# A change to a kernel

A Trainium2 kernel in raw Bass. Each change is traced through the code before it is run; then its result is given, and at the end why.

## The inputs

From the reference program:

~~~python
D_MODEL = 1024
BATCH = 1
SEQ = 512
DEPTH = 1
N_MEM = 256
XATTN_HEADS = 4
XATTN_HEAD_DIM = D_MODEL // XATTN_HEADS
D_FF = 2816
GLA_HEADS = 4
GLA_DK = 64
GLA_DV = 128
GLA_KEY_W = GLA_HEADS * GLA_DK
GLA_VAL_W = GLA_HEADS * GLA_DV
GATE_RANK = 16
GATE_TAU = 16.0
CHUNK = 64
CONV_W = 512
CONV_K = 3
D_MIX = GLA_VAL_W + CONV_W
EPS = 1e-6
IN_SPLITS = (GLA_KEY_W, GLA_KEY_W, GLA_VAL_W, GLA_VAL_W, GATE_RANK, GATE_RANK,
             CONV_W, CONV_W, CONV_W)
D_IN = sum(IN_SPLITS)
DEPTH_2 = 2
N_MIXERS = 2
N_META = 16
N_HEADS = 16
QK_NOPE_DIM = 64
QK_ROPE_DIM = 32
QK_HEAD_DIM = QK_NOPE_DIM + QK_ROPE_DIM
V_HEAD_DIM = 64
Q_LORA_RANK = 384
KV_LORA_RANK = 256
ROPE_THETA = 10000.0
Q_BLOCK = 128
POOL_WINDOWS = (2, 4, 8, 16)
N_POOL_GROUPS = len(POOL_WINDOWS)
POOL_GROUP_DIM = D_MODEL // N_POOL_GROUPS
CONV_WIDTH = 3
NORM_EPS = 1e-6
N_MLA_LAYERS = len(range(0, DEPTH_2, N_MIXERS))
N_POOL_LAYERS = DEPTH_2 - N_MLA_LAYERS
_drawn_inputs = setup_inputs
def setup_inputs(seed=0):
    out = dict(first_inputs(seed))
    for name, value in second_inputs(seed + 1).items():
        if name != "x":
            out[name + "_2"] = value
    return out
def setup_inputs(seed=0):
    import zlib
    import numpy as np
    out = dict(_drawn_inputs(seed))
    spreads = {}
    factors = {'ffn1_norm': 3.031,
     'gla_norm': 5.481,
     'conv_b': 3.444,
     'xattn_norm': 8.0,
     'mem_norm': 7.861,
     'ffn2_norm': 5.431,
     'ffn_conv_b_2': 5.291}
    for name, (base, spread) in spreads.items():
        noise = np.random.default_rng([zlib.crc32(name.encode()), seed]).standard_normal(out[name].shape)
        drawn = base * np.exp(spread * noise) if base else spread * noise
        out[name] = __import__('jax').numpy.asarray(drawn.astype(out[name].dtype))
    for name, factor in factors.items():
        out[name] = (out[name] * factor).astype(out[name].dtype)
    return out
~~~

## The kernel

This version passes the check below. Parts that the changes do not touch are left out, as marked.

~~~python
from contextlib import ExitStack
import numpy as np
import concourse.bass as bass
from concourse import mybir
F32 = mybir.dt.float32
F32R = mybir.dt.float32r
U32 = mybir.dt.uint32
ALU = mybir.AluOpType
ACT = mybir.ActivationFunctionType
AX = mybir.AxisListType
P = 128
D = 1024
# ... lines 13 to 32 left out
MH, NOPE, ROPE, VD = 16, 64, 32, 64
# ... lines 34 to 93 left out
    def wait(self, eng, key):
        eng.wait_ge(self.sem, self.order[key])
# ... lines 96 to 99 left out
class Seven:
    def __init__(self, n, nt, f0, inv, index, last, x_form):
        self.n, self.nt, self.f0, self.inv, self.index = n, nt, f0, inv, index
# ... lines 103 to 119 left out
def program(nc, ctx, A, out):
# ... lines 121 to 147 left out
    def column(name, index, tile, n=1):
        for g, group in enumerate(GROUP_ROWS):
            at = 0
            for nm, ix, rows in group:
                if nm == name and ix == index:
# ... lines 153 to 294 left out
    PS = [ctx.enter_context(nc.psum_tensor(f"PS{i}", [P, 2, 512], F32)) for i in range(4)]
# ... lines 296 to 342 left out
    pe_m = Signal(sem("pe_m"))
    job_summed = Signal(sem("job_summed"))
    job_read = Signal(sem("job_read"))
    act_m = Signal(sem("act_m"))
    dve_m = Signal(sem("dve_m"))
# ... lines 348 to 425 left out
    for p in range(MH // 2):
# ... lines 427 to 456 left out
    O_OUT = PHASE["mla"] + 6 + 3 * MH // 4
# ... lines 458 to 475 left out
        at = PHASE[name] + 2 * SEVEN_PARTS[0][1] + KD
# ... lines 477 to 490 left out
    def slot_free(act, n):
# ... lines 492 to 511 left out
        elif O_OUT + 5 <= n < O_OUT + KD:
            pe_m.wait(act, ("s", MH - 1, 1))
        elif PHASE["cffn0"] <= n < PHASE["cffn0"] + 4:
            pe_m.wait(act, ("pv", len(SEQ) // 2 - 1))
# ... lines 516 to 656 left out
    def psv(pair, blk):
        return PS[pair][:, 0, :] if blk == 1 else PS[pair][:, :, 0:width(blk) // 2]
# ... lines 659 to 666 left out
        at = LAST_AT if blk == 3 else 0
# ... lines 668 to 702 left out
    def outs_of(pair, blk):
        return [(PS[pair][:, c, 0:w], c0, w) for c, c0, w in chunks(blk)]
    def pe_norm(pe, s, pair, blk):
        pe.wait_ge(acc_done, KD * s + KD)
        for ps, c, w in outs_of(pair, blk):
            ins = nc.tensor.matmul(ps, ones, acc[:, c:c + w], start=True, stop=True)
        return ins
    def pe_square(pe, s, pair, blk, k):
        pe.wait_ge(sq_done, KD * s + k + 1)
        for ps, c, w in outs_of(pair, blk):
# ... lines 713 to 785 left out
    def dve_norm(dve, link, s, pair, blk, rc=0):
# ... lines 787 to 791 left out
        if rc:
            link(nc.vector.tensor_scalar(ms[:, w:w + rc], PS[pair][:, 1, 0:rc], 1.0 / D, EPS, ALU.mult, ALU.add))
        total = PS[3][:, 1, :] if s == S_FFN1 else psv(pair, blk)
# ... lines 795 to 798 left out
    def gain_of(name, index):
        return lambda m: column(name, index, m)
# ... lines 801 to 807 left out
    def row_loads():
        loads = []
        for g, group in enumerate(GROUP_ROWS):
            at = 0
            for name, index, n in group:
                v = A[name]
                for ix in ((index,) if isinstance(index, int) else index or ()):
# ... lines 815 to 938 left out
    def pe_last_rows(pe, n, pi, f0, nt):
        def turn_x(t, pair):
            for k in range(KD):
                ins = nc.tensor.transpose(PS[pair][:, k // 4, (k % 4) * P:(k % 4 + 1) * P],
# ... lines 943 to 1469 left out
    def act_out(act):
# ... lines 1471 to 1478 left out
        def x_rows(t, pair):
            turned.wait(act, ("x_out", t))
            act_end.inc(nc.scalar.activation(by_half(out_tok[:, t, :]), PS[pair][:, :, :], ACT.Copy), ("x_out", t))
# ... lines 1482 to 1562 left out
    def pe_mixer(pe):
# ... lines 1564 to 1638 left out
        def output(h, beside=None):
# ... lines 1640 to 1643 left out
            for t in range(4):
# ... lines 1645 to 1654 left out
                if t < 3 and beside:
                    tiles(beside[0], [beside[1] + t])
# ... lines 1657 to 1682 left out
        for at in range(KD):
# ... lines 1684 to 1763 left out
    def act_mixer(act):
# ... lines 1765 to 1839 left out
        act_out_units(act, n + W_OUT, S_XAT, beside=lambda m: act_memory(act, m))
    def act_out_units(act, n, s, d=None, gain=None, beside=None):
        for m in range(KD):
# ... lines 1843 to 1847 left out
            if beside:
                beside(m)
    def dve_out_units(dve, n, s, d=None, gain=None, beside=None):
        for m in range(KD):
# ... lines 1852 to 1856 left out
            if beside:
                beside(m)
    def dve_mixer(dve, link):
# ... lines 1860 to 1973 left out
        def lower(h):
            src = o_gla[:, h % 2, :] if h < 4 else cv[:, h - 4, :]
            dve.wait_ge(x_hi, KD * D_MIXO + MIXO_ORDER.index(h) + 1)
# ... lines 1977 to 1980 left out
        def normed(h):
            act_mix.wait(dve, ("osd", h))
            newton(link, OSD[h], OMS[h], rt[:, 0:S1], OSD[h])
            if h >= 2:
                dve.wait_ge(x_lo, KD * D_MIXO + MIXO_ORDER.index(h - 2) + 1)
# ... lines 1986 to 2019 left out
        dve_out_units(dve, n + W_OUT, S_XAT, beside=lambda m: dve_memory(dve, link, m))
# ... lines 2021 to 2036 left out
    def pe_xat(pe):
# ... lines 2038 to 2084 left out
        def beside(x):
# ... lines 2086 to 2092 left out
        def query(j):
            def ready(k):
                if j == 0:
                    pe.wait_ge(x_lo, KD * D_XAT + k + 1)
                if j >= 2 and k == KD // 2:
                    beside(2 * (j - 2))
# ... lines 2099 to 2104 left out
            if j >= 2:
                beside(2 * (j - 2) + 1)
# ... lines 2107 to 2250 left out
        if static(m) and m == 0:
            dve.wait_ge(meta_hi, 1)
            nc.vector.tensor_tensor(XLO[:, :, 0:META], meta_t[:, :, :], XHI[:, :, 0:META].bitcast(F32),
                                    ALU.subtract).then_inc(meta_lo, 1)
        dve.wait_ge(x_hi, m + (KD * D_MLA + 1))
        nc.vector.scalar_tensor_tensor(XLO[:, m, META:S2], xt(m, 1), fin_gain(m), XHI[:, m, META:S2].bitcast(F32), ALU.mult,
                                       ALU.subtract).then_inc(x_lo, 1)
        dve_acc(dve, S_FIN, m, j, S1)
    def act_fin(act):
        for k in range(KD):
            if k == KD // 2:
                hi_to(act, PHASE["mla"] + 2)
            act.wait_ge(acc_done, KD * S_MLA + k - 1)
            nc.scalar.activation(sq[:, k % 2, 0:S1], xt(k, 1), ACT.Square, scale=G_FIN(k)).then_inc(sq_done, 1)
        hi_to(act, PHASE["mla"] + 3)
        act.wait_ge(norm_ms, S_MLA + 1)
        act_rsqrt(act, sd[:, 0:S2], ms[:, 0:S2]).then_inc(norm_sd, 2)
    def dve_fin(dve, link):
        dve.wait_ge(norm_sum, len([x for x in range(S_FIN + 1) if x not in PE_SUMMED]))
        fin_sum = PS[(PHASE["mla"] + 2) % 4][:, 0, :]
        nc.vector.tensor_scalar(fin_ms, fin_sum, 1.0 / D, EPS, ALU.mult, ALU.add).then_inc(norm_ms, 1)
        link(nc.vector.memset(ms[:, 0:META], EPS))
        nc.vector.tensor_copy(acc[:, 0:META], meta_sq[:, :])
        dve.wait_ge(norm_ms, S_FIN + 1)
        link(nc.vector.tensor_scalar(ms[:, META:S2], fin_ms, EPS, None, ALU.mult))
        for k in range(KD):
            dve.wait_ge(sq_done, KD * S_MLA + k + 1)
            to = acc[:, META:S2]
            if k == 0:
                nc.vector.tensor_copy(to, sq[:, 0, 0:S1]).then_inc(acc_done, 1)
            else:
                dve.wait_ge(acc_done, KD * S_MLA + k)
                nc.vector.tensor_tensor(to, to, sq[:, k % 2, 0:S1], ALU.add).then_inc(acc_done, 1)
        dve.wait_ge(norm_sum, len([x for x in range(S_MLA + 1) if x not in PE_SUMMED]))
        nc.vector.scalar_tensor_tensor(two(ms[:, 0:S2]), psv((PHASE["mla"] + 3) % 4, 2), 1.0 / D, two(ms[:, 0:S2]), ALU.mult,
                                       ALU.add).then_inc(norm_ms, 1)
        dve.wait_ge(norm_sd, S_MLA + 1)
        newton(link, rn[:, 0:S2], ms[:, 0:S2], rt[:, 0:S2], sd[:, 0:S2])
    FIN_X_AT = {14: 0, 24: 1, 34: 2, 44: 3, 54: 4, 64: 5, 70: 6, 74: 7}
    def dve_fin_x(dve, link, x):
        if x == 5:
            dve.wait_ge(fin_sd, 1)
            newton(link, fin_rn[:, :], fin_ms, rt[:, 0:S1], fin_rn[:, :])
        if x in FIN_X_AT:
            k = FIN_X_AT[x]
            link(nc.vector.scalar_tensor_tensor(xt(k, 1), xt(k, 1), G_FIN(k), fin_rn[:, :], ALU.mult, ALU.mult))
    ITEMS = (4, 2, 1, 3, 0)
    KEYS = {j: META + P * j for j in range(5)}
    QROW = {j: max(META + P * (j - 1), 0) for j in range(5)}
    OFF = {}
    for j in ITEMS:
        OFF[j] = sum((i + 1) * P for i in ITEMS[:ITEMS.index(j)])
    WIDE = PS[0][:, :, :].rearrange("p b c -> p (b c)")
    TURN = PS[2][:, :, :].rearrange("p b c -> p (b c)")
    PLACE = {4: WIDE[:, 0:528], 2: WIDE[:, 528:800], 1: WIDE[:, 800:944], 3: PS[1][:, 0, 0:400], 0: PS[1][:, 0, 400:416]}
    GROUPS = ((4, 2, 1), (3, 0))
    NI = len(ITEMS)
    PAIRS = MH // 2
    SEQ = [(2 * p + a, j) for p in range(PAIRS) for j in ITEMS for a in range(2)]
    def group_of(j):
        return 0 if j in GROUPS[0] else 1
    class Job:
        def __init__(self, unit, kind, at, last):
            self.unit, self.kind, self.at, self.last = unit, kind, at, last
    def kv_jobs(t):
        at = [("k", (a, c)) for a in range(2) for c in range(2)] + [("v", (0, 1)), ("v", (2, 3)), ("v", (4,))]
        return [Job(3 * t + 1, kind, (t,) + x if kind == "k" else (t, x), i == len(at) - 1) for i, (kind, x) in enumerate(at)]
    def q_jobs(p):
        return [Job(3 * (p // 2) + 2 * (p % 2), "q", (p, a, c), a == 1 and c == 1) for a in range(2) for c in range(2)]
    FIRST_JOBS = q_jobs(0) + kv_jobs(0)
    JOB_SLOTS = (0, 1, 2, 3, 4, 5, 6, 7, 8, 9, 10, 11, 14, 16, 18)
    PRE_JOBS = q_jobs(1)
    JOB_AT = {x: [] for x in range(len(SEQ))}
    for t in range(MH // 4):
        beside = q_jobs(2 * t + 1) + (q_jobs(2 * t + 2) + kv_jobs(t + 1) if t + 1 < MH // 4 else [])
        for i, job in zip(JOB_SLOTS, beside):
            if t or i >= len(PRE_JOBS):
                JOB_AT[4 * NI * t + i].append(job)
    JOBS = FIRST_JOBS + PRE_JOBS + [job for x in range(len(SEQ)) for job in JOB_AT[x]]
    job_summed.declare(*[(j.kind, j.at) for j in JOBS if not j.last])
# ... lines 2331 to 2343 stand in the diff
        return JOBS[same[-1]] if same else None
    def job_wait(eng, job, n, signal, unit_signal):
        if job.last:
            eng.wait_ge(unit_signal, n + job.unit + 1)
        else:
            signal.wait(eng, (job.kind, job.at))
    SCORES_AT = {4: (2, 0), 6: (2, 1), 7: (3, 0), 9: (3, 1)}
    def scores_at(x):
        if x % (2 * NI) not in SCORES_AT:
            return None
        d, g = SCORES_AT[x % (2 * NI)]
        h = 2 * (x // (2 * NI)) + d
        return (h, g) if h < MH else None
    def pe_mla_order():
        o = [("s", h, g) for h in range(2) for g in range(2)]
        for x in range(len(SEQ)):
            o.append(("t", x))
            if scores_at(x):
                o.append(("s",) + scores_at(x))
            if x % 2 == 0 and x:
                o.append(("pv", x // 2 - 1))
        return o + [("pv", len(SEQ) // 2 - 1)]
    PROBS_AT = {0: ((1, 1),), 1: ((1, 3),), 2: ((1, 0),), 5: ((2, 4),), 6: ((2, 2), (2, 1)), 7: ((2, 3),),
                8: ((2, 0), (3, 4)), 9: ((3, 2),)}
    PROBS_FIRST = ((0, 4), (0, 2), (0, 1), (0, 3), (0, 0), (1, 4), (1, 2))
    def probs_at(x):
        return [(2 * (x // (2 * NI)) + d, j) for d, j in PROBS_AT.get(x % (2 * NI), ()) if 2 * (x // (2 * NI)) + d < MH]
    def evac_at(x):
        p, i = x // (2 * NI), x % (2 * NI)
        if i == 5:
            return (p, 1)
        if i == 2 and p:
            return (p - 1, 0)
        return None
    def act_mla_order():
        o = [("p",) + at for at in PROBS_FIRST]
        for x in range(len(SEQ)):
            o.append(("tc", x))
            o += [("p",) + at for at in probs_at(x)]
            if evac_at(x):
                o.append(("oh",) + evac_at(x))
        return o + [("oh", PAIRS - 1, 0)]
    MAXIMA_AT = {0: (1, 1), 5: (2, 0), 7: (2, 1), 8: (3, 0)}
    def maxima_at(x):
        if x % (2 * NI) not in MAXIMA_AT:
            return None
        d, g = MAXIMA_AT[x % (2 * NI)]
        h = 2 * (x // (2 * NI)) + d
        return (h, g) if h < MH else None
    SCALED_AT = {6: ((2, 4), (2, 2)), 7: ((2, 1),), 8: ((2, 3),), 9: ((2, 0), (3, 4)), 0: ((1, 2),), 1: ((1, 1),),
                 2: ((1, 3),), 3: ((1, 0),)}
    SCALED_FIRST = ((0, 4), (0, 2), (0, 1), (0, 3), (0, 0))
    def scaled_at(x):
        return [(2 * (x // (2 * NI)) + d, j) for d, j in SCALED_AT.get(x % (2 * NI), ()) if 2 * (x // (2 * NI)) + d < MH]
    def dve_mla_order():
        o = [("max", 0, j) for j in GROUPS[0] + GROUPS[1]] + [("pn",) + at for at in SCALED_FIRST]
        o += [("max", 1, j) for j in GROUPS[0]] + [("pn", 1, 4)]
        for x in range(len(SEQ)):
            if maxima_at(x):
                h, g = maxima_at(x)
                o += [("max", h, j) for j in GROUPS[g]]
            o += [("pn",) + at for at in scaled_at(x)]
            if evac_at(x):
                o.append(("ol",) + evac_at(x))
        return o + [("ol", PAIRS - 1, 0)]
    pe_m.declare("qsum", "sums", "dup", *pe_mla_order())
    act_m.declare(*[(a, t) for t in range(5) for a in ("chi", "csq")], "qsd", "kvsd", "krope", *act_mla_order())
    dve_m.declare(*[(a, t) for t in range(4) for a in ("clo", "cacc")], ("clo", 4), "qms", ("cacc", 4), "kr", "kvms", "ct",
                  "rkv",
                  *dve_mla_order())
    def latent(t):
        if t < 3:
            return cq_hi[:, t, 0:S2], cq_lo[:, t, 0:S2], column("mla_q_norm_2", 0, t), acc, t
        return ckv_hi[:, t - 3, 0:S2], ckv_lo[:, t - 3, 0:S2], column("mla_kv_norm_2", 0, t - 3), r_kv, t - 3
    def two(ap):
        return ap.rearrange("p (c w) -> p c w", c=2)
    flat_cq = cq[:, :, :].rearrange("p t w -> p (t w)")
    kv_ms, kv_sd = flat_cq[:, 0:S2 + 5], flat_cq[:, S2 + 6:2 * S2 + 11]
    def pe_mla(pe):
        n = PHASE["mla"]
        for j in range(6):
# ... lines 2425 to 2430 left out
            def ready(k, j=j):
# ... lines 2432 to 2435 left out
                if j == 5 and k == 2:
                    pe.wait_ge(unit_read, n + 4)
                    dve_m.wait(pe, ("cacc", 2))
# ... lines 2439 to 2446 left out
        dve_m.wait(pe, ("cacc", 4))
# ... lines 2448 to 2450 left out
        dve_m.wait(pe, "qms")
# ... lines 2452 to 2456 left out
        for job in FIRST_JOBS[:2]:
            pe_job(pe, n, job)
        dve_m.wait(pe, "kr")
# ... lines 2460 to 2462 left out
        dve_m.wait(pe, "kvms")
        for i, job in enumerate(FIRST_JOBS[2:], 2):
# ... lines 2465 to 2469 left out
        for job in PRE_JOBS[:3]:
# ... lines 2471 to 2474 left out
        job_wait(pe, PRE_JOBS[3], n, job_read, unit_read)
        for x in range(len(SEQ)):
            pe_turn(pe, x)
            if scores_at(x):
                pe_scores(pe, n, *scores_at(x))
            for job in JOB_AT[x]:
                pe_job(pe, n, job)
            if x % 2 == 0 and x:
                pe_values(pe, n, x // 2 - 1)
            if x in EARLY_OUT:
                pe_mla_out(pe, n + 3 * MH // 4, *EARLY_OUT[x])
        pe_values(pe, n, len(SEQ) // 2 - 1)
        n += 3 * MH // 4
        act_m.wait(pe, ("p", MH - 1, GROUPS[1][-1]))
        pe_out_half(pe, n, 1, 0, ks=range(KD - 1))
        dve_m.wait(pe, ("ol", PAIRS - 1, 0))
        pe_mla_out(pe, n, 0, range(KD - 1, KD))
        pe_h.inc(pe_out_half(pe, n, 1, 0, ks=range(KD - 1, KD)), ("oa", 1))
        for j in range(2, KD):
            if j == 3:
                pe.wait_ge(unit_read, n + 1)
            if j > 3:
                act_h.wait(pe, ("ma", j - 3))
            pe_h.inc(pe_out_half(pe, n, j, 0), ("oa", j))
        def sum_a(k):
            if k == 4:
                dve_h.wait(pe, ("aa", KD - 1))
                pe_h.inc(nc.tensor.matmul(PS[SUM_PAIR][:, 0, 0:CW], ones, acc[:, 0:CW], start=True, stop=True), "sa")
        for j in range(1, KD):
            if j > 3:
                pe.wait_ge(unit_read, n + j - 2)
            pe_out_half(pe, n, j, 1, sum_a if j == 1 else None).then_inc(unit_summed, 1)
    def pe_out_half(pe, n, j, c, ready=None, ks=None):
        return pe_unit(pe, n + j, 0, FLAT[n + j], lambda k: hi(k, 2), lambda k: lo(k, 2), outs_of(out_pair(j), 2)[c:c + 1],
                       ready, signal=False, wait=False, ks=ks)
    SUM_PAIR = 2
    def pe_skewed(pe, n):
        def half(j, c, ready):
            return pe_unit(pe, n + j, 0, FLAT[n + j], lambda k: hi(k, 2), lambda k: lo(k, 2),
                           outs_of((n + j) % 4, 2)[c:c + 1], ready, signal=c == 1, wait=False)
        def sums():
            pe.wait_ge(acc_done, KD * (S_MLAP + 1))
            nc.tensor.matmul(PS[SUM_PAIR][:, 1, 0:CW], ones, acc[:, CW:S2], start=True, stop=True).then_inc(norm_sum, 1)
            dve_h.wait(pe, ("ah", KD - 1))
            pe_h.inc(nc.tensor.matmul(PS[SUM_PAIR][:, 0, 0:CW], ones, acc[:, 0:CW], start=True, stop=True), "sha")
        def first_a(k):
            if k == 3:
                sums()
            dve_h.wait(pe, ("la", k))
        act_h.wait(pe, ("ma", KD - 1))
        half(0, 0, first_a)
        half(1, 0, None)
        half(2, 0, None)
        dve_h.wait(pe, "msha")
        half(3, 0, None)
        pe.wait_ge(unit_read, n)
        half(0, 1, lambda k: pe.wait_ge(x_lo, KD * D_CF0 + k + 1))
        half(1, 1, None)
        def sum_b(k):
            if k == 4:
                pe.wait_ge(acc_done, KD * (S_CF0 + 1))
                nc.tensor.matmul(PS[SUM_PAIR][:, 1, 0:CW], ones, acc[:, CW:S2], start=True, stop=True).then_inc(norm_sum, 1)
        half(2, 1, sum_b)
        pe.wait_ge(norm_ms, S_CF0 + 1)
        half(3, 1, None)
    EARLY_OUT = {x: (j, ks) for x, j, ks in (
        (len(SEQ) - 9, 0, range(0, 1)), (len(SEQ) - 8, 0, range(1, 2)), (len(SEQ) - 7, 0, range(2, 3)),
        (len(SEQ) - 6, 0, range(3, 4)), (len(SEQ) - 5, 0, range(4, 5)), (len(SEQ) - 4, 0, range(5, 6)),
        (len(SEQ) - 3, 0, range(6, 7)))}
    def out_pair(j):
        return (0, 1, 3)[j % 3]
    def pe_mla_out(pe, n, j, ks):
        if ks[0] == 0 and j == 0:
            act_m.wait(pe, ("p", MH - 1, GROUPS[0][-1]))
            dve_m.wait(pe, ("ol", PAIRS - 3, 0))
        if j == 0 and ks[0] == KD - 2:
            dve_m.wait(pe, ("ol", PAIRS - 2, 0))
        pe_unit(pe, n + j, 0, FLAT[n + j], lambda k: hi(k, 2), lambda k: lo(k, 2), outs_of(out_pair(j), 2),
                signal=ks[-1] == KD - 1, wait=ks[0] == 0, ks=ks)
    def pe_job(pe, n, job):
        ahead = job_ahead(job)
        if ahead:
            job_wait(pe, ahead, n, job_read, unit_read)
        m = n + job.unit
        pe.wait_ge(lo_done, 2 * (m + 1))
        s, bank = m % SPLIT, job_bank(job)
        if job.kind == "v":
            for i, j in enumerate(job.at[1]):
                for k in range(2):
                    c0 = (2 + k) * 2 * P
                    wh, wl = w_hi[:, s, c0:c0 + 2 * P], w_lo[:, s, c0:c0 + 2 * P]
                    for w, x, st, sp_ in ((wh, ckv_hi, k == 0, False), (wl, ckv_hi, False, False), (wh, ckv_lo, False, k == 1)):
                        ins = nc.tensor.matmul(bank[:, i * 256:(i + 1) * 256], x[:, k, j * P:(j + 1) * P], w, start=st, stop=sp_)
        else:
            _, a, c = job.at
            x_hi_, x_lo_, kt = (cq_hi, cq_lo, 3) if job.kind == "q" else (ckv_hi, ckv_lo, 2)
            for k in range(kt):
                c0 = (2 * k + a) * P
                wh, wl = w_hi[:, s, c0:c0 + P], w_lo[:, s, c0:c0 + P]
                for w, x, st, sp_ in ((wh, x_hi_, k == 0, False), (wh, x_lo_, False, False), (wl, x_hi_, False, k == kt - 1)):
                    ins = nc.tensor.matmul(bank[:, 0:CW], w, x[:, k, c * CW:(c + 1) * CW], start=st, stop=sp_)
        if job.last:
            ins.then_inc(unit_summed, 1)
        else:
            job_summed.inc(ins, (job.kind, job.at))
    def pe_scores(pe, n, h, g):
        if g == 0:
            pe.wait_ge(unit_read, n + q_jobs(h // 2)[0].unit + 1)
            job_read.wait(pe, ("k", (h // 4, 1, 1)))
        if h:
            for j in GROUPS[g]:
                act_m.wait(pe, ("p", h - 1, j))
        def product(j, c0, c1, start, stop):
            q, k = q4[:, h % 4, QROW[j]:QROW[j] + P], k8[:, h % 8, c0:c1]
            return nc.tensor.matmul(PLACE[j][:, c0:c1], q, k, start=start, stop=stop)
        if g == 0:
            product(4, 0, 512, True, True)
            product(4, 512, 528, True, False)
            product(2, 0, KEYS[2], False, False)
            ins = product(1, 0, KEYS[1], False, True)
        else:
            product(3, 0, KEYS[3], True, False)
            ins = product(0, 0, KEYS[0], False, True)
        pe_m.inc(ins, ("s", h, g))
    def turn_at(x):
        h, j = SEQ[x]
        at = 512 * (h % 2) if j < 4 else 0
        return TURN[:, at:at + (j + 1) * P]
    def pe_turn(pe, x):
        h, j = SEQ[x]
        dve_m.wait(pe, ("pn", h, j))
        if x and (j == 4 or (j == 2 and h % 2 == 0)):
            act_m.wait(pe, ("tc", x - 1))
        elif x >= 2:
            act_m.wait(pe, ("tc", x - 2))
        for i in range(j + 1):
            k0 = OFF[j] + i * P
            ins = nc.tensor.transpose(turn_at(x)[:, i * P:(i + 1) * P], pr[:, h % 2, k0:k0 + P], ident)
        pe_m.inc(ins, ("t", x))
    def pe_values(pe, n, y):
        p, j = y // NI, ITEMS[y % NI]
        if p and j == 4:
            dve_m.wait(pe, ("ol", p - 1, 1))
        if p and j == 2:
            dve_m.wait(pe, ("ol", p - 1, 0))
        if j == 4 and p % 2 == 0:
            pe.wait_ge(unit_read, n + kv_jobs(p // 2)[0].unit + 1)
        act_m.wait(pe, ("tc", 2 * y + 1))
        nq = META if j == 0 else P
        for i in range(j + 1):
            for a in range(2):
                h, p0 = 2 * p + a, VD * a
                dst = PS[3][p0:p0 + VD, 1, 0:P] if j == 4 else PS[3][p0:p0 + VD, 0, QROW[j]:QROW[j] + nq]
                ins = nc.tensor.matmul(dst, v4[:, h // 4 % 2, i, h % 4 * VD:(h % 4 + 1) * VD], pt[:, (2 * y + a) % 4, i, 0:nq],
                                       start=(i == 0), stop=(i == j))
        pe_m.inc(ins, ("pv", y))
    def prob(h, j):
        return pr[:, h % 2, OFF[j]:OFF[j] + KEYS[j]]
    def evacuated(part):
        return (slice(0, 400), PS[3][:, 0, 0:400]) if part == 0 else (slice(400, S2), PS[3][:, 1, 0:P])
    HI_AT = {5: 4, 9: 5, 19: 6}
    HELD_AT = {73: 2, 74: 3, 76: 4, 77: 5, 79: 6}
    A_HALF, B_HALF = slice(0, CW), slice(CW, S2)
    SQ_B = [sq[:, 0, A_HALF], sq[:, 1, A_HALF], sq[:, 0, B_HALF], sq[:, 1, B_HALF], g_act[:, A_HALF], g_act[:, B_HALF],
            hid[:, A_HALF], hid[:, B_HALF]]
    pe_h.declare(*[("oa", j) for j in range(1, KD)], "sa", "sha")
    act_h.declare(("qa", 0), *[(a, j) for j in range(1, KD) for a in ("qa", "ma")], "sda",
                  *[(a, k) for k in range(KD) for a in ("ha", "qh")], "sdha")
    dve_h.declare(*[("aa", j) for j in range(KD)], "msa",
                  *[(a, k - d) for k in range(KD + 2) for a, d in (("ps", 0), ("la", 1), ("pa", 0), ("ah", 2)) if 0 <= k - d < KD],
                  "msha")
    def act_mla(act):
        n = PHASE["mla"]
        hi_to(act, n + 4)
        for t in range(5):
            if t in (1, 3):
                hi_to(act, n + 5 + t // 2)
            act.wait_ge(unit_read, n + t + 1)
            h, _, g, _, _ = latent(t)
            act_m.inc(nc.scalar.activation(h, cq[:, t % 3, :], ACT.Identity, scale=g), ("chi", t))
            if t >= 2:
                dve_m.wait(act, ("cacc", t - 2))
            act_m.inc(nc.scalar.activation(sq[:, t % 2, 0:S2], cq[:, t % 3, :], ACT.Square), ("csq", t))
        dve_m.wait(act, "qms")
        act_m.inc(act_rsqrt(act, sd[:, 0:S2], ms[:, 0:S2]), "qsd")
        hi_to(act, n + 7)
        dve_m.wait(act, "kvms")
        act_m.inc(act_rsqrt(act, kv_sd, kv_ms), "kvsd")
        n += 6
        pe_m.wait(act, "dup")
        for i in range(8):
            ins = nc.scalar.activation(two(k8[NOPE:, i, :]), PS[3][NOPE:, :, 0:CW], ACT.Copy)
        act_m.inc(ins, "krope")
        act_rsqrt(act, fin_rn[:, :], fin_ms).then_inc(fin_sd, 1)
        hi_to(act, n + 3)
        def probs(h, j):
            dve_m.wait(act, ("max", h, GROUPS[group_of(j)][-1]))
            if h >= 2:
                pe_m.wait(act, ("t", SEQ.index((h - 2, j))))
            act_m.inc(nc.scalar.activation(prob(h, j), PLACE[j], ACT.Exp, bias=mst[:, h, j, 0:1], accum_out=mst[:, h, j, 1:2]),
                      ("p", h, j))
        def turned_copy(x):
            h, j = SEQ[x]
            pe_m.wait(act, ("t", x))
            if x >= 4:
                pe_m.wait(act, ("pv", x // 2 - 2))
            nq = P if j else META
            act_m.inc(nc.scalar.activation(pt[:, x % 4, 0:j + 1, 0:nq], turn_at(x).rearrange("p (i q) -> p i q", q=P)[:, :, 0:nq],
                                           ACT.Copy), ("tc", x))
        def upper(p, part):
            at, src = evacuated(part)
            pe_m.wait(act, ("pv", NI * p if part else NI * p + NI - 1))
            act_m.inc(nc.scalar.activation(XHI[:, p, at], src, ACT.Copy), ("oh", p, part))
        act.wait_ge(mla_zero, 1)
        for at in PROBS_FIRST:
            probs(*at)
        for x in range(len(SEQ)):
            t, i = x // (4 * NI), x % (4 * NI)
            if i in HI_AT:
                hi_to(act, n + min(3 * t + HI_AT[i], 3 * MH // 4 + 1))
            if x in HELD_AT:
                hi_to(act, O_OUT + HELD_AT[x])
            turned_copy(x)
            for at in probs_at(x):
                probs(*at)
            if evac_at(x):
# ... lines 2701 to 2757 left out
    def dve_mla(dve, link):
        n = PHASE["mla"]
        R = rn[:, 0:S2]
        for t in range(5):
# ... lines 2762 to 2767 left out
            dve_m.inc(nc.vector.scalar_tensor_tensor(l, cq[:, t % 3, :], g, h.bitcast(F32), ALU.mult, ALU.subtract), ("clo", t))
            if t == 4:
                pe_m.wait(dve, "qsum")
                dve_m.inc(nc.vector.tensor_scalar(two(ms[:, 0:S2]), psv(0, 2), 1.0 / QL, EPS, ALU.mult, ALU.add), "qms")
            act_m.wait(dve, ("csq", t))
            if at == 0:
                dve_m.inc(nc.vector.tensor_copy(a[:, 0:S2], sq[:, t % 2, 0:S2]), ("cacc", t))
            else:
                dve_m.wait(dve, ("cacc", t - 1))
                dve_m.inc(nc.vector.tensor_tensor(a[:, 0:S2], a[:, 0:S2], sq[:, t % 2, 0:S2], ALU.add), ("cacc", t))
# ... lines 2778 to 2781 left out
        dve_m.inc(nc.vector.tensor_tensor(q4[:, 1, :], q4[:, 0, :], rope, ALU.mult), "kr")
        pe_m.wait(dve, "sums")
        link(nc.vector.tensor_scalar(two(kv_ms[:, 0:S2]), psv(1, 2), 1.0 / KVL, EPS, ALU.mult, ALU.add))
        dve_m.inc(nc.vector.tensor_scalar(kv_ms[:, S2:S2 + 5], PS[0][:, 0, 0:5], 1.0 / KVL, EPS, ALU.mult, ALU.add), "kvms")
        act_m.wait(dve, "qsd")
        newton(link, ct[:, :], ms[:, 0:S2], rt[:, 0:S2], sd[:, 0:S2])
        dve_m.inc(nc.vector.scalar_tensor_tensor(ct[:, :], rope, MLA_SCALE, ct[:, :], ALU.mult, ALU.mult), "ct")
        act_m.wait(dve, "kvsd")
        w = S2 + 5
        newton(link, r_kv[:, 0:w], kv_ms, rt[:, 0:w], kv_sd, lambda ins: dve_m.inc(ins, "rkv"))
        dve_m.wait(dve, "rkv")
        n += 6
        for job in FIRST_JOBS:
# ... lines 2795 to 2798 left out
        def maximum(h, j, masked):
            dve.wait_ge(scores_masked, masked)
            dve_m.inc(nc.vector.tensor_reduce(mst[:, h, j, 0:1], PLACE[j], AX.X, ALU.max, negate=True), ("max", h, j))
# ... lines 2802 to 2814 left out
        def scaled(h, j):
            act_m.wait(dve, ("p", h, j))
            link(nc.vector.reciprocal(mst[:, h, j, 2:3], mst[:, h, j, 1:2]))
            dve_m.inc(nc.vector.tensor_scalar(prob(h, j), prob(h, j), mst[:, h, j, 2:3], None, ALU.mult), ("pn", h, j))
        def lower(p, part):
            at, src = evacuated(part)
            act_m.wait(dve, ("oh", p, part))
            dve_m.inc(nc.vector.tensor_tensor(XLO[:, p, at], src, XHI[:, p, at].bitcast(F32), ALU.subtract), ("ol", p, part))
# ... lines 2823 to 2835 left out
        for x in range(len(SEQ)):
            if maxima_at(x):
                maxima(*maxima_at(x))
            for job in JOB_AT[x - 1] if x else ():
# ... lines 2840 to 2920 left out
    def dve_job(dve, n, job):
        job_wait(dve, job, n, job_summed, unit_summed)
        bank, r = job_bank(job), []
        if job.kind == "q":
# ... lines 2925 to 2927 left out
        elif job.kind == "k":
# ... lines 2929 to 2941 left out
        else:
            job_read.inc(r[-1], (job.kind, job.at))
# ... lines 2944 to 2959 left out
    PRODUCT_BANKS = [(3, 0), (2, 0), (3, 1), (2, 1), (0, 1), (0, 0)]
    def product_bank(i):
        pair, c = PRODUCT_BANKS[i % 6]
        return PS[pair][:, c, 0:QW[i // KD]]
# ... lines 2964 to 2997 left out
    def keep_busy(times, pair=0):
        for _ in range(times):
            nc.tensor.matmul(PS[pair][:, 1, 0:P], ident, ident, start=True, stop=True)
# ... lines 3001 to 3074 left out
        (first_out, _, wa), (second_out, at, wb) = outs_of(3, 3)
# ... lines 3076 to 3505 left out
def kernel(**inputs):
# ... lines 3507 to 3510 left out
    for name in INPUTS + ("const",):
        a = constant_tile() if name == "const" else np.ascontiguousarray(inputs[name])
        arrays["in_" + name] = a
        views[name] = nc.dram_tensor("in_" + name, a.shape, mybir.dt.from_np(a.dtype), kind="ExternalInput").ap()
    out = nc.dram_tensor("out_0", (1, S1, D), F32, kind="ExternalOutput").ap()
# ... lines 3516 to 3518 left out
~~~

## The check

Each version is built for the chip and then run in the instruction-level simulator with its race detector on. The run must end, and the outputs must be finite and agree with the reference within bounds. A version can fail by a data race, a semaphore race, a deadlock, NaN or inf, wrong values, a read of memory that it has not written, or a refusal by the build. The simulator fills memory that was never written with NaN and refuses most reads of bytes that still belong to an earlier tile.

## Change 1, to the kernel above

~~~diff
--- before.py
+++ after.py
@@ -2331,13 +2331,16 @@
     job_read.declare(*[(j.kind, j.at) for j in JOBS if not j.last])
     JOB_BANKS = [(2, 0), (2, 1), (0, 0), (0, 1), (1, 0), (1, 1), (2, 0), (2, 1), (3, 0), (3, 1), (1, 1),
                  (3, 0), (3, 1), (2, 0), (2, 1)]
-    LATE_BANK = (1, 1)
+    LATE_BANK, SECOND_BANK = (1, 1), (3, 2)
     KEY_BANK = 8
     def bank_at(at):
-        return JOB_BANKS[at] if at < len(JOB_BANKS) else LATE_BANK
+        if at < len(JOB_BANKS):
+            return JOB_BANKS[at]
+        beside = [job for x in range(len(SEQ)) for job in JOB_AT[x] if job.kind != "v"]
+        return SECOND_BANK if JOBS[at].kind != "v" and beside.index(JOBS[at]) % 2 else LATE_BANK
     def job_bank(job):
         pair, c = bank_at(JOBS.index(job))
-        return PS[pair][:, c, :]
+        return PS[3][:, 1, P:] if (pair, c) == SECOND_BANK else PS[pair][:, c, :]
     def job_ahead(job):
         at = JOBS.index(job)
         same = [i for i in range(at) if bank_at(i) == bank_at(at)]
~~~

### Trace

1. Hunks, in order.
   - `LATE_BANK, SECOND_BANK = (1, 1), (3, 2)` adds a second bank key.
   - `bank_at` leaves `JOBS` indices 0..14 on `JOB_BANKS`. Beyond them, every second non-"v" job takes `SECOND_BANK`.
   - `job_bank` maps that key to `PS[3][:, 1, P:]`, which is pair 3, bank 1, columns 128..511.
   - `job_ahead` is unedited, but it compares the new keys.

2. Which jobs move? `FIRST_JOBS` has 4+7 = 11 entries and `PRE_JOBS` has 4, so the 15 entries of `JOB_BANKS` end where the loop jobs start. For t=0, slots 0..3 are skipped; slots 4..7 hold `q_jobs(2)`, 8..11 the "k" jobs, and 14, 16, 18 the "v" jobs. `beside` numbers x=4..11 as 0..7, so x=5, 7, 9, 11 take `SECOND_BANK`. For t=1, x=20..31 are 8..19, giving x=21, 23, 25, 27, 29, 31. For t=3, x=60..63 start at 32, giving x=61 and 63. Jobs compare by identity, and every non-"v" job past index 14 is in `beside`, so `index` cannot fail.

3. Does the shape fit? Columns 128..511 are 384 wide. Query and key jobs write `bank[:, 0:CW]`, and CW is half of 528, or 264, so columns 128..391 are used. A "v" job would write up to column 512, but `JOBS[at].kind != "v"` keeps it on `LATE_BANK`. This closes.

4. Who else uses pair 3, bank 1 in the loop? `pe_values` writes `PS[3][p0:p0 + VD, 1, 0:P] if j == 4`, and `evacuated` reads `PS[3][:, 1, 0:P]` for part 1, on ScalarE in `upper` and on VectorE in `lower`. The columns are disjoint from the jobs', so no data is overwritten.

   Do the start flags damage a sum? A job's `start` at k=0 clears written-bits over the whole bank, and so does the value product's over its quadrants. Each group is issued entirely within one call, and the Trainium skill's PSUM page says that a clear changes bits, not data. No partial sum is open across calls, so the values survive.

5. Does disjointness of columns suffice across engines? The PSUM page says no: two engines touching one bank × quadrant at once collide whatever the columns. Ordering must therefore be by bank.

6. First trip, x=5. At x=2, PE issues `pe_values` with y=0 (p=0, j=4), filling bank (3,1) columns 0..127. `evac_at(5)` is (0,1), so after `turned_copy(5)` ScalarE runs `upper(0,1)`, whose wait is `("pv", 0)`, and reads the bank on all 128 partitions. PE at x=5 runs `pe_turn(pe, 5)`, no scores (5 is not in `SCORES_AT`), then `pe_job`.

   Does that job wait for the reader? `job_ahead` finds no earlier job under key (3,2), so `if ahead:` is skipped. What remains is `pe.wait_ge(lo_done, 2 * (m + 1))`, for weights of unit n+3. The printed `hi_to(act, n + 3)` precedes the loop, and `hi_to` at i=5 stands before `turned_copy`, hence before `upper`. Even the later conversion would not imply that ("oh", 0, 1) or ("ol", 0, 1) had finished. `pe_turn(5)` waits on ("pn", 1, 2) and ("tc", 3), both earlier than ("oh", 0, 1).

   So the PE writes of the x=5 job and the ScalarE read, then the VectorE read in `lower`, share all four quadrants with no ordering. `turned_copy(5)` is released by ("t", 5), the instruction just before the job on PE, so the two are likely adjacent in time.

7. Does a wait elsewhere cover it? `dve_m.wait(pe, ("ol", p - 1, 1))` stands in `pe_values` for j=4; the first such wait on PE is at x=12. It comes after the x=5 job and guards only the value product. The suspicion stands.

8. Opposite direction: the job at x=11 is read by VectorE in its x=12 trip, through `JOB_AT[x - 1]`. PE at x=12 issues y=5 (p=1, j=4), writing bank (3,1). Its waits are ("ol", 0, 1), ("tc", 11) and, when p is even, a unit; here p=1. None names the x=11 job's read. This is a second unordered pair on the bank.

9. Middle trip: x=25 has i=5 within its pair, so ("oh", 2, 1) meets a second-bank job again. Its ahead is the x=23 job, whose read precedes that evacuation, so it repeats x=5. At x=7, the ahead is the x=5 job, read in VectorE's x=6 trip.

10. Deadlock? Production and read order of jobs are unchanged; only which earlier read PE awaits differs, and it is always an earlier job. No cycle appears. The body of `dve_job` is partly left out, but it takes its bank from the same `job_bank`.

11. Ranking: the x=5 PE write against the ScalarE and VectorE evacuation of bank (3,1) comes first, followed by the x=11/x=12 pair. Values, shapes and waits otherwise hold. The forecast is that the race detector reports an unordered PSUM bank conflict.

Verdict before the run: it fails with a data race (chance of passing: 5 in 100).

### Result

The version failed with a data race.

~~~text
PsumBankConflict: PSUM bank conflict (core 0): Activation READ(PS3) and the earlier PE WRITE(PS3) both use PSUM bank 7, partitions 0-31, and nothing orders them: the earlier instruction is PE instruction #6636 and engine Activation is only synchronized with PE instructions through #6627.
Prior Instruction I-14650 :  PE Matmult out=[dt.float32@PS3_set+640:[[1024, 128], [1, 264]]] in=[dt.float32r@cq_hi_set+1416:[[1728, 128], [1, 264]], dt.float32r@w_lo_set+512:[[2048, 128], [1, 128]]] start_tensor_calc=False stop_tensor_calc=True tile_size=(128, 128) tile_position=(0, 0)  update:S[job_summed]++1
Current Instruction I-5048 : ACT Activation wait:S[pe_m]>=11 out=[dt.float32r@XHI_set+400:[[4608, 128], [1, 128]]] in=[dt.float32@PS3_set+512:[[1024, 128], [1, 128]], 0, 1, 0] func=ActivationFunctionType.Copy  update:S[act_m]++1
~~~

## Trying a fix

Step 6 found it: PE #6636 ends the nine products of x=5's `("q", (2, 0, 1))`, columns from 640; ScalarE's `upper(0, 1)` reads from 512, synchronized through #6627. Steps 8 and 9 hold too. Jobs at x=23, 43 fall between value product and evacuation, so move them, and add both waits.

~~~diff
--- before.py
+++ after.py
@@ -2334,9 +2334,9 @@
     LATE_BANK, SECOND_BANK = (1, 1), (3, 2)
     KEY_BANK = 8
+    SECOND = {job: x for x in range(len(SEQ)) for job in JOB_AT[x] if job.kind != "v" and x % 2 and x % (2 * NI) != 3}
     def bank_at(at):
         if at < len(JOB_BANKS):
             return JOB_BANKS[at]
-        beside = [job for x in range(len(SEQ)) for job in JOB_AT[x] if job.kind != "v"]
-        return SECOND_BANK if JOBS[at].kind != "v" and beside.index(JOBS[at]) % 2 else LATE_BANK
+        return SECOND_BANK if JOBS[at] in SECOND else LATE_BANK
     def job_bank(job):
         pair, c = bank_at(JOBS.index(job))
@@ -2559,4 +2559,6 @@
         if ahead:
             job_wait(pe, ahead, n, job_read, unit_read)
+        if job in SECOND:
+            dve_m.wait(pe, ("ol", (SECOND[job] - 5) // (2 * NI), 1))
         m = n + job.unit
         pe.wait_ge(lo_done, 2 * (m + 1))
@@ -2619,4 +2621,6 @@
         if p and j == 4:
             dve_m.wait(pe, ("ol", p - 1, 1))
+            before = [job for job, x in SECOND.items() if x < 2 * y + 2]
+            job_wait(pe, before[-1], n, job_read, unit_read)
         if p and j == 2:
             dve_m.wait(pe, ("ol", p - 1, 0))
~~~

Bank 7 now alternates under waits: ("ol", p, 1) orders both evacuation reads before the next job, and the job's read precedes the next value product. Jobs at x=23, 43 and 63 return to LATE_BANK; waiting there for an evacuation that needs a later transpose would deadlock. At x=5 the evacuation needs only transposes already issued. Left-out VectorE steps remain the main risk, likely small. Chance of passing: 88 in 100.

The patched version passed the check.

The run confirms the patched orders in the simulator, not on a chip; no hunk was tested alone. The patch cures the fault and keeps 15 of 18 moved jobs. The x=23, 43 and 63 jobs return to `LATE_BANK`, losing alternation there; x=63 falls between value product and evacuation as x=23 and 43 do. "needs only transposes already issued" is false: ("oh", 0, 1) also needs ("pv", 0) and, through ("p", 2, 4), the scores of x=4. Both are already issued. The forecast's "likely small" risk guessed at left-out VectorE steps.

## Why change 1 failed

The deciding rule, from the Trainium skill's PSUM page, is that two engines need ordering per bank and quadrant, whatever the columns. Before the change, in the loop, the value products had this bank to themselves, and `pe_values` waits for ("ol", p - 1, 1). The page records collisions with wrong reads, so such an overlap in time on a chip can give wrong results; no chip run was made.

The trace in hindsight. The forecast was right. Steps 5 and 6 decided it: ordering by bank, then the x=5 job with no ahead against `upper(0, 1)`.

Step 6 has one false detail: "`pe_turn(5)` waits on ("pn", 1, 2)". SEQ[5] is (1, 1), so the wait is ("pn", 1, 1); it still precedes ("ol", 0, 1), and the conclusion holds.

Step 8's second pair, the x=11 job's read against y=5, is unordered in the printed lines, though not named by the message; the patched version waits for that job's read there. Step 9 takes the x=23 job only as the ahead of x=25. stands itself between ("pv", 10) and ("oh", 2, 1), where a wait for ("ol", 2, 1) would deadlock.

Step 6 leans on `hi_to`, whose body is left out, and step 10 on `dve_job`, whose body is partly left out. The result settles that the `lo_done` wait does not order the first pair.

To carry over. When a job moves into unused columns of an occupied PSUM bank, check that it is ordered against every other engine's access to that bank and quadrant, in both directions; `job_ahead` compares only jobs, so it finds no evacuation under any key. Where the job is issued before a step that the awaited access itself needs, a wait deadlocks; the access can then be ordered after the job and its read, or the job can use another bank or be issued later.
